# A change to a kernel

A Trainium2 kernel in raw Bass. Each change is traced through the code before it is run; then its result is given, and at the end why.

## The inputs

From the reference program:

~~~python
D_MODEL = 1024
BATCH = 1
SEQ = 512
DEPTH = 1
DEC_BATCH = 8
DEC_SEQ = 8
PAST_LEN = 4096
PAGE_SIZE = 128
BRANCH_W = 512
CHUNK = 128
GM_GROUPS = 8
GM_HD = BRANCH_W // GM_GROUPS
RW_HEADS = 8
RW_HD = BRANCH_W // RW_HEADS
RW_W_LORA = 64
RW_A_LORA = 64
RW_G_LORA = 128
RW_COLS = 3 * BRANCH_W + RW_W_LORA + RW_A_LORA + RW_G_LORA
XA_HEADS = 4
XA_HD = BRANCH_W // XA_HEADS
N_MEM = 256
N_BRANCH = 3
IN_COLS = 2 * BRANCH_W + RW_COLS + BRANCH_W + N_BRANCH * D_MODEL
IN_SPLITS = (BRANCH_W, 2 * BRANCH_W, 2 * BRANCH_W + RW_COLS, 3 * BRANCH_W + RW_COLS)
RW_SPLITS = (BRANCH_W, 2 * BRANCH_W, 3 * BRANCH_W, 3 * BRANCH_W + RW_W_LORA,
             3 * BRANCH_W + RW_W_LORA + RW_A_LORA)
N_GROUPS = 4
EXP_PER_GROUP = 8
EXP_TOPK = 2
EXP_FF = 512
RMS_EPS = 1e-6
LN_EPS = 1e-5
GN_EPS = 64e-5
kernel_name = "hybrid_gmlp_rwkv7_memxattn_hiermoe_step"
~~~

The reference program's inputs, by name, type and shape:

~~~text
x_prompt: float32 [1, 512, 1024]
x_sample: float32 [8, 8, 1024]
state_rwkv_S: float32 [1, 8, 8, 64, 64]
state_rwkv_shift: float32 [1, 8, 1792]
cache_mem_k: float32 [1, 8, 256, 4, 128]
cache_mem_v: float32 [1, 8, 256, 4, 128]
mem_prompt: float32 [1, 256, 1024]
norm1_g: float32 [1, 1024]
w_in: float32 [1, 1024, 6400]
gate_b: float32 [1, 3072]
gm_ln_g: float32 [1, 512]
gm_ln_b: float32 [1, 512]
gm_ws: float32 [1, 8, 128, 128]
gm_bs: float32 [1, 8, 128]
rw_mu: float32 [1, 1792]
rw_w0: float32 [1, 512]
rw_w2: float32 [1, 64, 512]
rw_a0: float32 [1, 512]
rw_a2: float32 [1, 64, 512]
rw_g2: float32 [1, 128, 512]
rw_k_k: float32 [1, 512]
rw_k_a: float32 [1, 512]
rw_r_k: float32 [1, 8, 64]
rw_lnx_g: float32 [1, 512]
rw_lnx_b: float32 [1, 512]
xa_wk: float32 [1, 1024, 512]
xa_wv: float32 [1, 1024, 512]
w_branch: float32 [1, 3, 512, 1024]
w_out: float32 [1, 1024, 1024]
norm2_g: float32 [1, 1024]
rg_w: float32 [1, 1024, 4]
rg_b: float32 [1, 4]
re_w: float32 [1, 4, 1024, 8]
re_b: float32 [1, 4, 8]
e_wg: float32 [1, 4, 8, 1024, 512]
e_wu: float32 [1, 4, 8, 1024, 512]
e_wd: float32 [1, 4, 8, 512, 1024]
final_g: float32 [1024]
~~~

## The kernel

This version passes the check below. Parts that the changes do not touch are left out, as marked.

~~~python
from contextlib import ExitStack
import concourse.bass as bass
import concourse.mybir as mybir
import numpy as np
from concourse.alu_op_type import AluOpType as ALU
ACT = mybir.ActivationFunctionType
AX = mybir.AxisListType
F32 = mybir.dt.float32
F32R = mybir.dt.float32r
I32 = mybir.dt.int32
U32 = mybir.dt.uint32
D = 1024
KD = D // 128
SEQ = 512
DB, DS = 8, 8
NS = DB * DS
# ... lines 17 to 19 left out
TILES = [(128 * t, 128) for t in range(SEQ // 128)] + [(SEQ, NS)]
C = 64
# ... lines 22 to 30 left out
EX = NG * NE
FF = 512
CAP = 64
# ... lines 34 to 37 left out
RMS_EPS, LN_EPS, GN_EPS = 1e-6, 1e-5, 64e-5
# ... lines 39 to 45 left out
class Steps:
    def __init__(self, sem, names, ahead=0):
        self.sem, self.names, self.at, self.ahead = sem, list(names), {}, ahead
        self.next = 0
        for n, name in enumerate(self.names):
            assert name not in self.at, name
            self.at[name] = n + 1
    def done(self, instruction, name):
        assert self.names[self.next % len(self.names)] == name, (self.names[self.next % len(self.names)], name)
        self.next += 1
        instruction.then_inc(self.sem, 1)
    def wait(self, engine, name, i=0):
        value = i * len(self.names) + (self.ahead * len(self.names) + self.at[name])
        if isinstance(i, int):
            engine.wait_ge(self.sem, value)
        else:
            await_round(engine, self.sem, value)
    def before(self, engine, name, i):
        await_round(engine, self.sem, i * len(self.names) + ((self.ahead - 1) * len(self.names) + self.at[name]))
class Sequence:
    def __init__(self, engine, sem):
        self.engine, self.sem, self.base, self.n = engine, sem, 0, 0
# ... lines 68 to 80 left out
    def add(kind, src, width, parts, tiles=KD):
        step = width // parts
        for p in range(parts):
            n = sum(u[0] == kind for u in units)
            units.append((kind, n, src, p * step, (p + 1) * step, tiles))
# ... lines 86 to 103 left out
def build(nc, x_prompt, x_sample, state_rwkv_S, state_rwkv_shift, cache_mem_k, cache_mem_v, mem_prompt,
# ... lines 105 to 110 left out
    with ctx:
# ... lines 112 to 122 left out
        def sem(name):
            return ctx.enter_context(nc.semaphore(name))
        banks8 = ctx.enter_context(nc.psum_tensor("bank", [128, 8, 512], F32))
        psum = [banks8[:, b, :] for b in range(8)]
        def pair(u, m):
            return banks8[:, 4 * (u % 2) + 2 * m:4 * (u % 2) + 2 * m + 2, :]
        def prompt_of(u, m):
            return pair(u, m)[:, :, 0:256]
        def rwkv_pair(u, m):
            n = 2 * ((2 * u + m) % 3)
            return banks8[:, n:n + 2, :]
        def sample_of(u, m):
            return pair(u, m)[:, 1, 256:256 + NS]
        def two(ap):
            return ap.rearrange("p (a n) -> p a n", a=2)
        ident = sb("ident", [128, 128])
        i64 = sb("i64", [128, 64])
        ones = sb("ones", [128, 128])
        before = sb("before", [128, 128])
# ... lines 142 to 150 left out
        bs_s = sb("bs_s", [NS, GG])
        ssq = sb("ssq", [128, 8])
        rstd = sb("rstd", [128, 8])
# ... lines 154 to 187 left out
        mix = [sb(f"mix{n}", [128, NT], F32, spare_at + 2304 * n) for n in range(2)]
# ... lines 189 to 192 left out
        sq = [sb(f"sq{b}", [128, NT], F32, z + 2304 * b) for b in range(NB)]
# ... lines 194 to 222 left out
        wsn = sb("wsn", [NS, GG, NS], F32, z3 + 28672)
        wst = sb("wst", [NS, GG, NS], F32, z3 + 30720)
# ... lines 225 to 249 left out
        xsm = sb("xsm", [128, KD, 2 * NS], F32R, z + 18432)
# ... lines 251 to 255 left out
        msm = sb("msm", [128, KD, 2 * NS], F32R, spare_at + 18432)
# ... lines 257 to 265 left out
        iota_i = sb("iota_i", [128, CAP], I32, z + 25344)
        iota_f = sb("iota_f", [128, CAP], F32, z + 25600)
        far = sb("far", [128, SPAN * CAP * EX // 128], I32, z + 25856)
# ... lines 269 to 299 left out
        place1 = route_tile("place1", [128, 2 * 5, CAP])
# ... lines 301 to 305 left out
        sg = sb("sg", [CAP, FF], F32, z3 + 45056)
        h2 = sb("h2", [CAP, FF], F32, z3 + 47104)
        ht = [sb(f"ht{n}", [128, 4, CAP], F32, z3 + 49152 + 1024 * n) for n in range(2)]
        yh = sb("yh", [128, 2, 512], F32R, z3 + 36864)
        yl = sb("yl", [128, 2, 512], F32R, z3 + 51200)
        wse = [sb("wse0", [128, NT], F32R, z3 + 55296), sb("wse1", [128, NT], F32R, z + 18432 + 320)]
# ... lines 312 to 315 left out
        cs = route_tile("cs", [128, EX])
# ... lines 317 to 333 left out
        ig = route_tile("ig", [128, 1], U32)
        is_ = route_tile("is_", [128, 1], U32)
        g2x = route_tile("g2x", [128, 2, 4])
        assert cu <= 229368, cu
        fgb = sb("fgb", [128, D], F32, xnh_at + 32768)
# ... lines 339 to 344 stand in the diff
        xn2_rows = xn2_d.rearrange("t (a d) -> (t a) d", a=2)
        y_rows = y_d.rearrange("t (a d) -> (t a) d", a=2)
        tab_d = nc.dram_tensor("token_lists", (SPAN * CAP * EX, 1), I32, kind="Internal").ap()
        units = unit_plan()
        RWKV_UNITS = 7
# ... lines 350 to 363 left out
        Steps.constant = consts_ready
# ... lines 365 to 378 left out
        act_n1 = Steps(sem("act_n1"), ["table", ("sq", 0), ("root", 0), ("sq", 1), ("root", 1)] + both("hi", 0)
                       + [("sq", 2), ("root", 2)] + both("hi", 1) + [("sq", 3), ("root", 3)] + both("hi", 2) + [("sq", 4), ("root", 4)]
                       + both("hi", 3) + both("hi", 4) + ["par", "bs"])
        dve_n1 = Steps(sem("dve_n1"), ["clear", ("xn", 0), ("xn", 1)] + both("lo", 0) + [("xn", 2)] + both("lo", 1) + [("xn", 3)] + both("lo", 2)
# ... lines 383 to 390 left out
        act_r = Steps(sem("act_r"), [("t", 12), ("t", 13), "tanh", "gd"] + ZA[0:2] + [("t", 4), ("t", 5)] + ZA[2:6]
                      + [("sq", 0), ("sq", 1), ("t", 6), ("t", 7)] + ZA[6:8] + [("sq", 2), ("sq", 3), "root"]
                      + [("t", 0), ("t", 1)] + [("e1", b) for b in range(NB)] + [("t", 2), ("t", 3)] + [("m", b) for b in range(NB)]
                      + [("e3", b) for b in range(NB)] + [("t", b) for b in range(8, 12)] + [("row", n) for n in range(4)])
        dve_r = Steps(sem("dve_r"), ["prev"] + [("mixed", b) for b in MIX[0:6]] + [("sum", b) for b in range(NB)] + ["floor", "norm"]
                      + [("kkn", 0), ("b0", 0), ("kkn", 1), ("b0", 1), ("mixed", 0), ("kkn", 2), ("b0", 2), ("mixed", 1)]
                      + [("kkn", 3), ("b0", 3), ("mixed", 2), ("mixed", 3)] + [(w, b) for w in ("kf", "rk") for b in range(NB)]
                      + [("done", b) for b in range(NB)] + ["ends", "last"] + [("mixed", b) for b in range(8, 12)])
        pool_r = Steps(sem("pool_r"), [("last", b) for b in MIX])
        SMP = NC
        PAIRS = [(SMP, 0), (1, 2), (3, 4), (5, 6), (7,)]
# ... lines 402 to 431 left out
        pe_gn = Steps(sem("pe_gn"), [("mean", 0), ("bonus", 0), ("var", 0), ("bonus", 1), ("scale", 0), ("g", 0),
                                     ("mean", 1), ("bonus", 2), ("mean", 2), ("var", 1), ("var", 2), ("g", 1),
                                     ("scale", 1), ("scale", 2), ("g", 2)])
        act_gn = Steps(sem("act_gn"), [("sq", 0), ("root", 0), ("affine", 0), ("sq", 1), ("sq", 2), "xsm", "roots",
# ... lines 436 to 441 left out
        def states_of(a, h):
            return banks8[64 * a:64 * a + 64, 6:8, :].rearrange("p x (t q n) -> p q x t n", q=2, n=HD)[:, h]
# ... lines 444 to 477 left out
        act_o = Steps(sem("act_o"), [(w, c, t) for c in range(OUTS) for w, t in
                                     [("sq", 0), ("sq", 1), ("ht", 0), ("sq", 2), ("ht", 1), ("sq", 3), ("ht", 2), ("ht", 3),
                                      ("sq", 4), ("ht", 4)]])
        dve_o = Steps(sem("dve_o"), ["wr"] + [x for c in range(OUTS) for x in [("h", c, t) for t in range(5)] + ([("lg", c)] if c < OUTS - 1 else [])])
        pe_t = Steps(sem("pe_t"), ["pos", "lists", "codes", "weights"])
        mixed, added = sem("mixed"), sem("added")
# ... lines 484 to 498 stand in the diff
        wgu = [w[0].rearrange("g e (k p c) f -> (g e) p k (c f)", k=2, c=4) for w in (e_wg, e_wu)]
        wdn = e_wd[0].rearrange("g e (k p c) d -> (g e) p k (c d)", k=2, c=2)
        def moe_sp(sp):
            def load(e, n, halves=(0, 1)):
                slot = (3 * e + n) % NSLOT
# ... lines 504 to 507 left out
            sp.dma_start(fgb[:, :], final_g.rearrange("(a d) -> a d", a=1).to_broadcast([128, D])).then_inc(fg_loaded, 16)
# ... lines 509 to 521 left out
            for e in range(3, EX + 1):
                if e < EX:
                    for f in range(2):
                        pe_m.wait(sp, ("gu" if f else "gh", e - 3))
                        load(e, 0, (f,))
                        load(e, 1, (f,))
                if e > 3:
                    pe_m.wait(sp, ("d", e - 4))
                    load(e - 1, 2)
            pe_m.wait(sp, ("d", EX - 3))
            general_sp(sp)
            for t in range(4):
                dve_f.wait(sp, ("y", t))
                sp.dma_start(y_prompt[0, 128 * t:128 * t + 128, :], h[:, t, :]).then_inc(stored, 16)
            dve_f.wait(sp, ("y", 4))
            sp.dma_start(y_sample.rearrange("b t d -> (b t) d"), h[0:NS, 4, :]).then_inc(stored, 16)
# ... lines 538 to 553 left out
        def rows_step(pe, c, n):
            for what, i in ROWS_STEPS[n]:
                t = OUT_ORDER[i]
                tn = TILES[t][1]
                if what == "turn":
                    dve_o.wait(pe, ("h", c, i))
                    if i >= 2:
                        act_o.wait(pe, ("ht", c, i - 2))
                    for k in range(4):
                        d = 512 * c + 128 * k
                        mm = pe.transpose(psum[1 + i % 2][:, 128 * k:128 * k + tn], h[0:tn, t, d:d + 128], ident[0:tn, 0:tn])
                    pe_o.done(mm, ("turn", c, i))
                else:
                    if i == 0:
                        dve_o.wait(pe, ("lg", c - 1) if c else "wr")
                    act_o.wait(pe, ("ht", c, i))
# ... lines 570 to 573 left out
        def out_act(act, c):
            if c == 0:
                dve_o.wait(act, "wr")
                act.activation(rstd[:, 7:8], ones[:, 0:1], ACT.Sqrt)
            def square(i):
                t = OUT_ORDER[i]
                tn = TILES[t][1]
                dve_o.wait(act, ("h", c, i))
                if i or c:
                    act_o.wait(act, ("sq", c, i - 1) if i else ("sq", c - 1, 4))
                act_o.done(act.activation(sqj[0:tn, :], h[0:tn, t, 512 * c:512 * c + 512], ACT.Square,
                                          accum_out=ssqp[0:tn, c, t:t + 1]), ("sq", c, i))
            def turned(i):
                tn = TILES[OUT_ORDER[i]][1]
# ... lines 588 to 592 left out
                act_o.done(act.activation(hT[:, i % 2, :, 0:tn], psum[1 + i % 2][:, :].rearrange("p (k n) -> p k n", n=128)[:, :, 0:tn],
                                          ACT.Copy), ("ht", c, i))
# ... lines 595 to 604 left out
        def out_dve(dve, c):
            cols = slice(512 * c, 512 * c + 512)
            for i, t in enumerate(OUT_ORDER):
                tn = TILES[t][1]
# ... lines 609 to 612 left out
                hv = h[0:tn, t, cols]
                part = psum[WIDE_BANK["out"][t]]
                add = dve.tensor_tensor(hv, hv, part[0:tn, :], ALU.add)
                if t == 4:
                    add.then_inc(samples_in, 1)
                    dve.wait_ge(samples_in, c + 1)
                    add = dve.tensor_tensor(hv, hv, part[NS:2 * NS, :], ALU.add)
                dve_o.done(add, ("h", c, i))
            if c < OUTS - 1:
                pe_o.wait(dve, ("logits", c, 4))
                dve.tensor_copy(lg[:, 0:4, :], psum[3][:, 0:4 * 36].rearrange("p (t n) -> p t n", n=36))
                dve_o.done(dve.tensor_copy(lg[0:NS, 4, :], psum[3][0:NS, 4 * 36:5 * 36]), ("lg", 0))
            else:
                dve.memset(lg8[:, :, :], -1e30)
                dve_t.done(dve.memset(sel[:, :, :], 0.0), "clear")
                act_o.wait(dve, ("sq", c, 4))
                dve_o.wait(dve, "wr")
                dve_t.done(dve.tensor_reduce(ssq[:, 0:5], ssqp[:, :, :].rearrange("p c t -> p t c"), AX.X, ALU.add), "sumsq")
                dve_t.wait(dve, "sumsq")
                dve_t.done(dve.tensor_scalar(ssq[:, 0:5], ssq[:, 0:5], 1.0 / D, RMS_EPS, ALU.mult, ALU.add), "ms")
# ... lines 633 to 635 left out
        def moe_pe(pe):
# ... lines 637 to 641 left out
            pe.matmul(places, before[:, :], sel[:, :, :], start=True, stop=False, skip_group_check=True)
            for o in range(5):
                mm = pe.matmul(places[:, o + 1:6, :], ones[:, :], sel[:, o, :].unsqueeze(1).to_broadcast([128, 5 - o, EX]),
                               start=False, stop=(o == 4), skip_group_check=True)
# ... lines 646 to 648 left out
            for n in range(10):
                tn = TILES[n % 5][1]
# ... lines 651 to 655 left out
            for i in range(2):
                for t, (_, tn) in enumerate(TILES):
                    to = psum[6 - 2 * i][:, 128 * t:128 * t + tn] if t < 4 else psum[5][:, 64 * i:64 * i + 64]
                    mm = pe.matmul(to, code12[0:tn, i, t:t + 1].to_broadcast([tn, 128]), ident[0:tn, 0:tn], start=True, stop=True)
# ... lines 660 to 663 left out
            for n in range(10):
                tn = TILES[n % 5][1]
                for p in (0, 64):
                    mm = pe.matmul(psum[HT_BANK][p:p + 64, 0:EX], place1[0:tn, n, :], cw[0:tn, n, :], start=(n == 0), stop=(n == 9))
            pe_t.done(mm, "weights")
            def turn_in(e):
                pe.wait_ge(gathered[e % 2], 16 * (e // 2 + 1))
# ... lines 671 to 691 stand in the diff
                    dve_e.wait(pe, ("h", e - 1))
                for k in range(KD):
                    if k % 4 == 0:
                        for n in range(2):
                            pe.wait_ge(eslot_loaded[(3 * e + n) % NSLOT][k // 4], 16 * ((3 * e + n) // NSLOT + 1))
# ... lines 697 to 709 stand in the diff
                pe_m.done(mm, ("d", e))
            def turn_h(e):
                dve_e.wait(pe, ("h", e))
                if e >= 1:
                    dve_e.wait(pe, ("ht", e - 1))
                for f in range(4):
                    mm = pe.transpose(psum[HT_BANK][:, CAP * f:CAP * f + CAP], h2[:, 256 * (f // 2) + f % 2:256 * (f // 2) + 256:2], ident[0:CAP, 0:CAP])
                pe_m.done(mm, ("ht", e))
            turn_in(0)
            for e in range(EX):
                gate_up(e)
                if e + 1 < EX:
                    dve_e.wait(pe, ("xs", e))
                    turn_in(e + 1)
# ... lines 724 to 733 stand in the diff
            dve_t.wait(act, "rstd")
            dve_o.wait(act, ("h", OUTS - 1, 4))
            for t, (t0, tn) in enumerate(TILES):
                act_t.done(act.activation(x2[0:tn, t, :], h[0:tn, t, :], ACT.Identity, scale=rstd[0:tn, t:t + 1]), ("x2", t))
            for t, (t0, tn) in enumerate(TILES):
                act_t.wait(act, ("x2", t))
                act.dma_start(xn2_d[t0:t0 + tn, :], x2[0:tn, t, :]).then_inc(x2_stored, 16)
# ... lines 741 to 747 left out
            act_t.done(act.activation(vsel[:, :, SEQ:NT], psum[5][:, 0:2 * NS].rearrange("p (i n) -> p i n", i=2), ACT.Copy), "codes")
            for e in range(EX + 1):
                if e < EX:
                    pe_m.wait(act, ("gu", e))
                    if e >= 1:
                        dve_e.wait(act, ("h", e - 1))
                    act_e.done(act.activation(sg[:, :], psum[0][64:128, :], ACT.Silu), ("silu", e))
                if e == EX - 1:
                    act_e.wait(act, ("silu", e))
                    act.activation(rstd[:, 5:6], ones[:, 0:1], ACT.Sqrt)
                if e:
                    pe_m.wait(act, ("d", e - 1))
                    if e % 2 and e >= 3:
# ... lines 761 to 774 stand in the diff
        def moe_dve(dve, seq):
            act_t.wait(dve, "root")
            dve_t.done(dve.reciprocal(rstd[:, 0:5], rstd[:, 0:5]), "rstd")
            dve_t.wait(dve, "rstd")
            pe_o.wait(dve, ("logits", OUTS - 1, 4))
# ... lines 780 to 786 left out
            seq(dve.tensor_tensor(lg[0:NS, 4, :], lg[0:NS, 4, :], psum[3][0:NS, 4 * n36:5 * n36], ALU.add))
            seq(dve.tensor_tensor(lg[:, :, :], lg[:, :, :], wide(rstd[:, 0:5], n36), ALU.mult))
# ... lines 789 to 816 left out
            dve_t.done(dve.tensor_tensor(sel[0:NS, 4, :], oh12[0:NS, 0, 4, :], oh12[0:NS, 1, 4, :], ALU.add), "sel")
# ... lines 818 to 825 left out
            dve.tensor_scalar(turn12[:, 2, :, :], turn12[:, 0, :, :], float(CAP - 1), None, ALU.mult)
# ... lines 827 to 834 left out
            dve_t.done(dve.tensor_tensor(place1[:, :, :], iota_f[:, :].unsqueeze(1).to_broadcast([128, 10, CAP]),
                                         row12[:, :, :].rearrange("p k t -> p (k t)").unsqueeze(2).to_broadcast([128, 10, CAP]),
# ... lines 837 to 858 left out
            seq(dve.tensor_scalar(pcode_i[:, :], pcode_i[:, :], CAP * EX - 1, None, ALU.bitwise_and))
            for r in range(2):
                rows_ = slice(64 * r, 64 * r + 64)
                for n in range(2):
                    last = dve.tensor_copy(pcode[rows_, n, :], pcode_i[rows_, r ^ n:EX:2])
            seq(last)
            pe_t.wait(dve, "weights")
            seq(dve.tensor_copy(cs[:, :], psum[HT_BANK][:, 0:EX]))
            def normed(to):
                return dve.tensor_tensor(to[:, :, :].rearrange("p c (f n) -> p c f n", n=CAP),
                                         psum[XG_BANK][:, :].rearrange("p (c f n) -> p c f n", c=4, n=CAP),
                                         g2x[:, :, :].rearrange("p f c -> p c f").unsqueeze(3).to_broadcast([128, 4, 2, CAP]), ALU.mult)
            def evacuate(e):
                pe_m.wait(dve, ("t", e))
                if e >= 2:
                    pe_m.wait(dve, ("gu", e - 2))
                dve_e.done(normed(xs[e % 2]), ("xs", e))
            def choose(i):
                if i >= 1:
                    dve.wait_ge(mixed, 5 * i)
                for c in range(2):
                    last = dve.tensor_scalar(wse[c][:, :], vsel[:, 0, :], pcode[:, c, i:i + 1], None, ALU.is_equal)
                seq(last)
                for c in range(2):
                    last = dve.scalar_tensor_tensor(wse[c][:, :], vsel[:, 1, :], pcode[:, c, i:i + 1], wse[c][:, :], ALU.is_equal, ALU.add)
                dve_e.done(last, ("chosen", i))
            def add(i, t):
                tn = TILES[t][1]
                n = 5 * i + t
                bank = MIX_BANK[n % 2]
                if t == 0 and i:
                    dve.wait_ge(added, n)
                dve.wait_ge(mixed, n + 1)
                hv = h[0:tn, t, :].rearrange("p (c n) -> p c n", c=2)
                dve.tensor_tensor(hv, hv, banks8[0:tn, bank:bank + 2, :], ALU.add).then_inc(added, 1)
            evacuate(0)
            act_t.wait(dve, "codes")
            for e in range(EX + 1):
                if e >= 3 and e % 2:
                    for t in range(5):
                        add(e // 2 - 1, t)
                if e < EX:
                    act_e.wait(dve, ("silu", e))
                    if e >= 1:
                        pe_m.wait(dve, ("ht", e - 1))
# ... lines 904 to 938 stand in the diff
            pool.iota(iota_i[:, :], [[1, CAP]], base=0, channel_multiplier=0)
            pool.iota(val[:, :, :], [[1, 2], [256, 5]], base=0, channel_multiplier=2)
            pool_t.done(pool.memset(far[:, :], NOWHERE), "far")
            pool.wait_ge(unit_used, len(units))
            pool.iota(pcode_i[:, :], [[1, EX]], base=0, channel_multiplier=EX)
# ... lines 944 to 947 left out
            act_o.wait(pool, ("sq", OUTS - 1, 4))
# ... lines 949 to 952 left out
            def gather(e):
                if e >= 2:
                    pe_m.wait(pool, ("t", e - 2))
                pool.indirect_dma_start(xg[e % 2][:, :], None, xn2_rows, bass.IndirectOffsetOnAxis(il[:, e:e + 1].bitcast(U32), 0),
                                        bounds_check=2 * NT - 1, oob_is_err=False).then_inc(gathered[e % 2], 16)
            for e in range(EX):
                gather(e)
            general_pool(pool, seq)
        more_loaded, more_gathered, more_scattered = sem("more_loaded"), sem("more_gathered"), sem("more_scattered")
        pe_n = Steps(sem("pe_n"), ["t", "gu", "ht", "y"])
        act_n = Steps(sem("act_n"), ["silu", "ht"])
# ... lines 964 to 966 left out
        zeros = slots[3][:, 0:D]
        def some_overflow(engine):
            return engine.value_load(most_i[0:1, 0:1], min_val=0, max_val=NT) > CAP
        def general_sp(sp):
            with sp.If(some_overflow(sp)):
                dve_l.wait(sp, "zeros")
                for n in range(2 * NT // 128):
                    sp.dma_start(y_d[128 * n:128 * n + 128, :], zeros).then_inc(zeroed, 16)
                sp.wait_ge(listed, 160)
                for p in (0, 64):
                    sp.dma_start(tab[p:p + 64, :, :], tab_d.rearrange("(j s e) a -> s j (e a)", j=SPAN, s=CAP)).then_inc(tab_loaded, 16)
                with sp.Fori(0, EX) as e:
                    for n in range(3):
                        src = (wgu[n] if n < 2 else wdn)[bass.ds(e, 1)].rearrange("a p k f -> (a p) k f")
                        sp.dma_start(slots[n][:, :].rearrange("p (k n) -> p k n", k=2), src).then_inc(more_loaded, 16)
                    pe_n.wait(sp, "y", MORE * e + (MORE - 1))
                sp.wait_ge(more_scattered, 16 * EX * MORE)
                for t, (t0, tn) in enumerate(TILES):
# ... lines 985 to 991 stand in the diff
                        await_round(pe, more_gathered, 16 * r + 16)
                        for c in range(4):
                            mm = pe.transpose(psum[5][:, 128 * c:128 * c + 128], xg[0][:, c:512:4], ident[:, :])
                        pe_n.done(mm, "t")
                        await_round(pe, more_loaded, 48 * e + 48)
# ... lines 997 to 999 left out
                        for f in range(4):
                            mm = pe.transpose(psum[3][:, CAP * f:CAP * f + CAP], h2[:, 256 * (f // 2) + f % 2:256 * (f // 2) + 256:2], ident[0:CAP, 0:CAP])
                        pe_n.done(mm, "ht")
                        act_n.wait(pe, "ht", r)
                        pe_n.done(expert_out(pe, psum[4], ht[0], slots[2]), "y")
                dve_n.wait(pe, "y", EX * MORE - 1)
        def general_act(act):
            with act.If(some_overflow(act)):
                with act.Fori(0, EX) as e:
                    with act.Fori(0, MORE) as j:
                        r = MORE * e + j
                        pe_n.wait(act, "gu", r)
# ... lines 1012 to 1021 stand in the diff
                dve_l.done(dve.tensor_scalar(igt[:, :, :], igt[:, :, :], 1, None, ALU.logical_shift_left), "gather0")
                dve_l.done(dve.tensor_scalar(ist[:, :, :], tab[:, :, :], 1, None, ALU.logical_shift_left), "scatter0")
                dve_l.wait(dve, "scatter0")
                dve_l.done(dve.tensor_scalar(igt[64:128, :, :], igt[64:128, :, :], 1, None, ALU.bitwise_or), "gather")
                dve_l.done(dve.tensor_scalar(ist[64:128, :, :], ist[64:128, :, :], 1, None, ALU.bitwise_or), "scatter")
                with dve.Fori(0, EX) as e:
                    with dve.Fori(0, MORE) as j:
                        r = MORE * e + j
                        pe_n.wait(dve, "t", r)
                        dve_n.done(dve.tensor_tensor(xs[0][:, :, :].rearrange("p c (f n) -> p c f n", n=CAP),
                                                     psum[5][:, :].rearrange("p (c f n) -> p c f n", c=4, n=CAP),
                                                     g2x[:, :, :].rearrange("p f c -> p c f").unsqueeze(3).to_broadcast([128, 4, 2, CAP]), ALU.mult), "xs")
                        act_n.wait(dve, "silu", r)
# ... lines 1035 to 1037 left out
                dve.wait_ge(yb_loaded, 16 * 5)
                for t, (_, tn) in enumerate(TILES):
                    for k in range(2):
                        if k:
                            dve_l.wait(dve, ("more", t, 0))
# ... lines 1043 to 1048 stand in the diff
            with pool.If(some_overflow(pool)):
                for k in range(2):
                    for t, (_, tn) in enumerate(TILES):
                        pool.indirect_dma_start(tab_d, bass.IndirectOffsetOnAxis(addr[0:tn, k, t:t + 1], 0), val[0:tn, k, t:t + 1], None)\
                            .then_inc(listed, 16)
                dve_l.wait(pool, "scatter")
# ... lines 1055 to 1070 left out
        def _(sp):
# ... lines 1072 to 1102 left out
            sp.dma_start(x_sb[0:NS, 4, :], x_sample.rearrange("b t d -> (b t) d")).then_inc(x_loaded[4], 16)
# ... lines 1104 to 1149 left out
            store(gmlp_v_out[0].rearrange("b t w -> (b t) w"), vg[0:NS, 4, :])
# ... lines 1151 to 1190 left out
            sp.dma_start(h[0:NS, 4, :], x_sample.rearrange("b t d -> (b t) d")).then_inc(x2_loaded, 16)
            moe_sp(sp)
        @block.tensor
        def _(pe):
            def unit(u, between=None, parts=(0, 1)):
# ... lines 1196 to 1230 left out
                elif kind in ("u", "v", "out"):
# ... lines 1232 to 1235 left out
                    for i, t in enumerate(order):
                        t0, tn = TILES[t]
# ... lines 1238 to 1258 left out
                        for k in range(4):
                            x_h, x_l = hi_[:, 4 * half + k, t0:t0 + tn], lo_[:, 4 * half + k, t0:t0 + tn]
# ... lines 1261 to 1307 left out
            def turn_tile(t):
                dve_n1.wait(pe, ("xn", t))
                t0, tn = TILES[t]
# ... lines 1311 to 1350 left out
            def decay_or_rate(n):
                w, b = ZA[n]
                if n == 0:
                    dve_r.wait(pe, "prev")
                    act_r.wait(pe, "tanh")
                    dve_r.wait(pe, ("mixed", 12))
# ... lines 1357 to 1362 left out
            def norms():
                act_r.wait(pe, ("sq", NB - 1))
# ... lines 1365 to 1480 left out
            def turn_vb(c):
                n = TURNS.index(("vb", c))
                if c == SMP:
                    dve_st.wait(pe, "bw")
                    dve_r.wait(pe, ("mixed", 11))
# ... lines 1486 to 1500 left out
            def turn_pair(w, it):
# ... lines 1502 to 1507 left out
                t0, tn = C * PAIRS[it][0], C * len(PAIRS[it])
                for b in range(NB):
                    rows_ = bb[:, b, t0:t0 + tn] if w == "b" else pt[:, (2 * NB if w == "v" else NB) + b, t0:t0 + tn]
# ... lines 1511 to 1567 left out
            def sample_y(bank):
                for b, q in each_head():
                    mm = pe.matmul(head(bank, q, b), us_t[q, b, :], sx[set_of[SMP]][q, 0, b, :], start=False, stop=True,
                                   skip_group_check=True)
# ... lines 1572 to 1603 left out
            def gn_var(part, bank, tiles, tn):
                act_gn.wait(pe, ("sq", part))
# ... lines 1606 to 1627 left out
            for it in range(ROUNDS):
# ... lines 1629 to 1631 left out
                for n in range(6):
# ... lines 1633 to 1707 left out
                    if it == 4:
# ... lines 1709 to 1715 left out
                        elif n == 2:
                            dve_gn.wait(pe, ("bv", 0))
                            act_gn.wait(pe, ("sq", 0))
# ... lines 1719 to 1940 left out
        def _(act):
# ... lines 1942 to 1948 left out
            dve_n1.wait(act, "clear")
            act_n1.done(act.activation(rstd[:, 6:7], rstd[:, 7:8], ACT.Sqrt), "table")
            def root(t):
# ... lines 1952 to 1954 left out
                act_n1.wait(act, ("sq", t))
                act_n1.done(act.activation(rstd[:, t:t + 1], ssq[:, t:t + 1], ACT.Sqrt, bias=rstd[:, 7:8], scale=1.0 / D), ("root", t))
            def high(t):
                t0, tn = TILES[t]
# ... lines 1959 to 1978 left out
            def keep(b):
                n = MIX.index(b)
                if n >= 2:
                    dve_r.wait(act, ("mixed", MIX[n - 2]))
# ... lines 1983 to 1994 left out
            def square(b):
                dve_r.wait(act, ("mixed", NB + b))
                act_r.done(act.activation(sq[b][:, :], pt[:, NB + b, 0:NT], ACT.Square, scale=par[:, P_KK + b:P_KK + b + 1]), ("sq", b))
            for u in range(RWKV_UNITS):
# ... lines 1999 to 2005 left out
                if u == 0:
                    dve_r.wait(act, ("mixed", 12))
                    act_r.done(act.activation(pt[0:64, 12, 0:NT], pt[0:64, 12, 0:NT], ACT.Tanh), "tanh")
                    dve_r.wait(act, ("mixed", 13))
# ... lines 2010 to 2032 left out
                elif u == 4:
                    for b in range(NB):
                        dve_r.wait(act, ("b0", b))
                        act_r.done(act.activation(aa[b][:, :], aa[b][:, :], ACT.Identity, bias=par[:, P_OK + b:P_OK + b + 1],
                                                  scale=par[:, P_KA + b:P_KA + b + 1]), ("m", b))
# ... lines 2038 to 2199 left out
            def exps(name, rows, n, bank):
                dve_x.wait(act, ("max", name) if name is not None else "smax")
# ... lines 2202 to 2250 left out
            for u in range(first_unit["merge"], first_unit["out"]):
# ... lines 2252 to 2262 left out
                if b == 2:
                    dve_evac.wait(act, u)
                    act.activation(msm[:, d, 0:NS], mt[:, d, SEQ:NT], ACT.Copy).then_inc(samples_hi, 1)
# ... lines 2266 to 2271 left out
        def _(dve):
# ... lines 2273 to 2287 left out
            def rest(t):
                t0, tn = TILES[t]
# ... lines 2290 to 2316 left out
            def mixed(b):
# ... lines 2318 to 2354 left out
                    dve_r.done(dve.tensor_tensor(bb[:, b, :], bb[:, b, :], sig[b][:, :], ALU.mult), ("done", b))
# ... lines 2356 to 2479 left out
            for it in range(ROUNDS):
# ... lines 2481 to 2485 left out
                for n in range(6):
# ... lines 2487 to 2519 left out
                    if it == 4:
# ... lines 2521 to 2533 left out
                        elif n == 4:
                            pe_gn.wait(dve, ("bonus", 1))
                            dve_gn.done(dve.tensor_tensor(late_rows(1, gbv[1][:, :, :]), late_banks(1, 4), values(1), ALU.mult), ("bv", 1))
                            pe_gn.wait(dve, ("scale", 0))
# ... lines 2538 to 2540 left out
                            dve_gn.done(dve.tensor_tensor(o0, o0, g0_rows(gbv[0]), ALU.add), ("add", 0))
# ... lines 2542 to 2561 left out
            for part, bank in ((1, 0), (2, 2)):
                pe_gn.wait(dve, ("scale", part))
# ... lines 2564 to 2566 left out
                dve_gn.done(dve.tensor_tensor(o_late[part], o_late[part], late_rows(part, gbv[part][:, :, :]), ALU.add), ("add", part))
# ... lines 2568 to 2671 left out
            for u in range(first_unit["merge"], first_unit["out"]):
# ... lines 2673 to 2687 left out
                if b == 2:
# ... lines 2689 to 2691 left out
                    dve.tensor_tensor(msm[:, d, NS:2 * NS], mt[:, d, SEQ:NT], msm[:, d, 0:NS].bitcast(F32), ALU.subtract).then_inc(samples_lo, 1)
# ... lines 2693 to 2744 left out
                pool_r.done(pool.tensor_copy(ends_p[:, b, :], pt[:, b, SEQ:585:9]), ("last", b))
# ... lines 2746 to 2780 left out
~~~

## The check

Each version is built for the chip and then run in the instruction-level simulator with its race detector on. The run must end, and the outputs must be finite and agree with the reference within bounds. A version can fail by a data race, a semaphore race, a deadlock, NaN or inf, wrong values, a read of memory that it has not written, or a refusal by the build. The simulator fills memory that was never written with NaN and refuses most reads of bytes that still belong to an earlier tile.

## Change 1, to the kernel above

~~~diff
--- before.py
+++ after.py
@@ -339,6 +339,8 @@
         yb = [slots[6][:, 0:2048], slots[6][:, 2048:4096], slots[7][:, 0:2048], slots[7][:, 2048:4096], slots[8][:, 0:2048]]
         XG_BANK, HT_BANK, Y_BANK = 1, 2, 3
         MIX_BANK = [4, 6]
+        SUM_BANK = [6, 4, 0, 2]
+        MIX_AFTER = {1: (0, 1), 4: (2, 3), 7: (4,)}
         sqx = sb("sqx", [128, D], F32, z3 + 20480 + 8192)
         xn2_d = nc.dram_tensor("normed_tokens", (NT, D), F32, kind="Internal").ap()
         y_d = nc.dram_tensor("expert_outputs", (2 * NT, D), F32, kind="Internal").ap()
@@ -484,15 +486,15 @@
         TWO = EX // 2
         act_t = Steps(sem("act_t"), ["root"] + [("x2", t) for t in range(5)] + ["exp_g", "exp_e", "codes"])
         dve_t = Steps(sem("dve_t"), ["clear", "sumsq", "ms", "rstd", "lg", "dg", "sel", "places", "rows", "code", "lists", "addr", "de", "c12", "cw"])
-        dve_l = Steps(sem("dve_l"), ["zeros", "even", "gather0", "scatter0", "gather", "scatter"] + [("more", t, k) for t in range(5) for k in range(2)])
+        dve_l = Steps(sem("dve_l"), ["zeros", "saved", "even", "gather0", "scatter0", "gather", "scatter"] + [("more", t, k) for t in range(5) for k in range(2)] + ["restored"])
         pool_t = Steps(sem("pool_t"), ["far", "rows", "xg"])
         pe_m = Steps(sem("pe_m"), [x for e in range(EX + 1) for x in
                                    ([("t", 0)] if e == 0 else []) + ([("gh", e), ("gu", e)] if e < EX else []) + ([("t", e + 1)] if e + 1 < EX else [])
                                    + ([("d", e - 1)] if e else []) + ([("ht", e)] if e < EX else [])])
-        act_e = Steps(sem("act_e"), [x for e in range(EX + 1) for x in ([("silu", e)] if e < EX else []) + ([("yh", e - 1)] if e else [])])
+        act_e = Steps(sem("act_e"), [x for e in range(EX + 1) for x in ([("silu", e)] if e < EX else []) + ([("yh", e - 1, r) for r in range(2)] if e else [])])
         dve_e = Steps(sem("dve_e"), [x for e in range(EX + 1) for x in ([("xs", 0)] if e == 0 else [])
                                      + ([("h", e)] if e < EX else []) + ([("xs", e + 1)] if e + 1 < EX else [])
-                                     + ([("yl", e - 1)] if e else []) + ([("ht", e)] if e < EX else [])
+                                     + ([("ht", e)] if e < EX else []) + ([("yl", e - 1)] if e else [])
                                      + ([("chosen", e // 2)] if e % 2 else [])])
         act_f = Steps(sem("act_f"), [x for t in range(5) for x in [("sq", t), ("root", t)]])
         dve_f = Steps(sem("dve_f"), ["clear"] + [x for t in range(5) for x in (("inverse", t), ("y", t))])
@@ -671,21 +673,24 @@
                 for c in range(4):
                     mm = pe.transpose(psum[XG_BANK][:, 128 * c:128 * c + 128], xg[e % 2][:, c:512:4], ident[:, :])
                 pe_m.done(mm, ("t", e))
+            def mix_tile(t, bank, y, start, stop):
+                t0, tn = TILES[t]
+                for c in range(2):
+                    mm = pe.matmul(psum[bank + c][0:tn, :], wse[c][:, t0:t0 + tn], y[:, c, :], start=start, stop=stop, skip_group_check=True)
+                return mm
             def mix(i, t):
-                t0, tn = TILES[t]
                 n = 5 * i + t
                 if t == 0:
                     dve_e.wait(pe, ("chosen", i))
-                    act_e.wait(pe, ("yh", 2 * i + 1))
+                    dve_e.wait(pe, ("yl", 2 * i + 1))
                 if n >= 2:
                     pe.wait_ge(added, n - 1)
-                for y in (yh, yl):
-                    if t == 0 and y is yl:
-                        dve_e.wait(pe, ("yl", 2 * i + 1))
-                    for c in range(2):
-                        mm = pe.matmul(psum[MIX_BANK[n % 2] + c][0:tn, :], wse[c][:, t0:t0 + tn], y[:, c, :],
-                                       start=(y is yh), stop=(y is yl))
-                mm.then_inc(mixed, 1)
+                mix_tile(t, MIX_BANK[n % 2], yh, True, False)
+                mix_tile(t, MIX_BANK[n % 2], yl, False, True).then_inc(mixed, 1)
+            def sum_rows(t):
+                for c in range(2):
+                    mm = pe.matmul(psum[SUM_BANK[t] + c][:, :], ident[:, :], h[:, t, 512 * c:512 * c + 512], start=True, stop=False,
+                                   skip_group_check=True)
             def gate_up(e):
                 dve_e.wait(pe, ("xs", e))
                 if e >= 1:
@@ -697,13 +702,13 @@
                     mm = expert_in(pe, psum[0], xs[e % 2], slots[3 * e % NSLOT], slots[(3 * e + 1) % NSLOT], range(k, k + 1))
                     if k % 4 == 3:
                         pe_m.done(mm, ("gu" if k == 7 else "gh", e))
-                    if e >= 3 and e % 2 and 2 <= k <= 6:
-                        mix(e // 2 - 1, k - 2)
+                    if e >= 3 and e % 2:
+                        for t in MIX_AFTER.get(k, ()):
+                            mix(e // 2 - 1, t)
             def down(e):
                 dve_e.wait(pe, ("ht", e))
                 if e >= 1:
                     dve_e.wait(pe, ("yl", e - 1))
-                    act_e.wait(pe, ("yh", e - 1))
                 for f in range(2):
                     pe.wait_ge(eslot_loaded[(3 * e + 2) % NSLOT][f], 16 * ((3 * e + 2) // NSLOT + 1))
                     mm = expert_out(pe, psum[Y_BANK], ht[e % 2], slots[(3 * e + 2) % NSLOT], range(2 * f, 2 * f + 2), e % 2)
@@ -724,10 +729,26 @@
                 if e:
                     down(e - 1)
                 turn_h(e)
+            pe.wait_ge(added, 5 * TWO - 5)
+            sum_rows(0)
+            sum_rows(1)
+            sum_rows(2)
             down(EX - 1)
-            for t in range(5):
-                mix(TWO - 1, t)
+            dve_e.wait(pe, ("chosen", TWO - 1))
+            for r in range(2):
+                act_e.wait(pe, ("yh", EX - 1, r))
+            for t in range(3):
+                mix_tile(t, SUM_BANK[t], yh, False, False)
+            dve_e.wait(pe, ("yl", EX - 1))
+            for t in range(3):
+                mix_tile(t, SUM_BANK[t], yl, False, True).then_inc(mixed, 1)
+            sum_rows(3)
+            mix_tile(3, SUM_BANK[3], yh, False, False)
+            mix_tile(3, SUM_BANK[3], yl, False, True).then_inc(mixed, 1)
             general_pe(pe)
+            dve_f.wait(pe, ("y", 0))
+            mix_tile(4, SUM_BANK[0], yh, True, False)
+            mix_tile(4, SUM_BANK[0], yl, False, True).then_inc(mixed, 1)
         def moe_act(act, seq):
             dve_t.wait(act, "ms")
             act_t.done(act.activation(rstd[:, 0:5], ssq[:, 0:5], ACT.Sqrt), "root")
@@ -761,14 +782,19 @@
                         act.wait_ge(mixed, 5 * (e // 2))
                     for r in range(2):
                         rows_ = slice(64 * r, 64 * r + 64)
-                        last = act.activation(yh[rows_, r ^ (e - 1) % 2, :], psum[Y_BANK][rows_, :], ACT.Copy, scale=cs[rows_, e - 1:e])
-                    act_e.done(last, ("yh", e - 1))
+                        act_e.done(act.activation(yh[rows_, r ^ (e - 1) % 2, :], psum[Y_BANK][rows_, :], ACT.Copy, scale=cs[rows_, e - 1:e]),
+                                   ("yh", e - 1, r))
             general_act(act)
             for t, (_, tn) in enumerate(TILES):
-                act.wait_ge(added, 5 * TWO - 4 + t)
+                if t < 4:
+                    act.wait_ge(mixed, 5 * TWO - 4 + t)
+                    total = banks8[:, SUM_BANK[t]:SUM_BANK[t] + 2, :].rearrange("p c n -> p (c n)")
+                else:
+                    act.wait_ge(added, 5 * TWO - 4)
+                    total = h[0:tn, t, :]
                 if t >= 1:
                     act_f.wait(act, ("sq", t - 1))
-                act_f.done(act.activation(sqx[0:tn, :], h[0:tn, t, :], ACT.Square, accum_out=ssq[0:tn, t:t + 1]), ("sq", t))
+                act_f.done(act.activation(sqx[0:tn, :], total, ACT.Square, accum_out=ssq[0:tn, t:t + 1]), ("sq", t))
                 act_f.wait(act, ("sq", t))
                 act_f.done(act.activation(rstd[0:tn, t:t + 1], ssq[0:tn, t:t + 1], ACT.Sqrt, bias=rstd[0:tn, 6:7], scale=1.0 / D),
                            ("root", t))
@@ -904,35 +930,39 @@
                     dve_e.done(dve.tensor_tensor(h2[:, :], sg[:, :], psum[0][0:64, :], ALU.mult), ("h", e))
                 if e + 1 < EX:
                     evacuate(e + 1)
+                if e < EX:
+                    pe_m.wait(dve, ("ht", e))
+                    if e >= 2:
+                        pe_m.wait(dve, ("d", e - 2))
+                    dve_e.done(dve.tensor_copy(ht[e % 2][:, :, :], psum[HT_BANK][:, 0:256].rearrange("p (f n) -> p f n", n=CAP)), ("ht", e))
                 if e:
-                    act_e.wait(dve, ("yh", e - 1))
                     for r in range(2):
+                        act_e.wait(dve, ("yh", e - 1, r))
                         rows_ = slice(64 * r, 64 * r + 64)
                         c = r ^ (e - 1) % 2
                         last = dve.scalar_tensor_tensor(yl[rows_, c, :], psum[Y_BANK][rows_, :], cs[rows_, e - 1:e], yh[rows_, c, :],
                                                         ALU.mult, ALU.subtract)
                     dve_e.done(last, ("yl", e - 1))
-                if e < EX:
-                    pe_m.wait(dve, ("ht", e))
-                    if e >= 2:
-                        pe_m.wait(dve, ("d", e - 2))
-                    dve_e.done(dve.tensor_copy(ht[e % 2][:, :, :], psum[HT_BANK][:, 0:256].rearrange("p (f n) -> p f n", n=CAP)), ("ht", e))
                 if e % 2:
                     choose(e // 2)
             dve_f.done(dve.memset(rstd[:, 6:7], RMS_EPS), "clear")
             dve.wait_ge(fg_loaded, 16)
-            for t in range(5):
-                add(TWO - 1, t)
             general_dve(dve)
             def final(t):
                 tn = TILES[t][1]
                 act_f.wait(dve, ("root", t))
                 dve_f.done(dve.reciprocal(rstd[0:tn, t:t + 1], rstd[0:tn, t:t + 1]), ("inverse", t))
                 dve_f.wait(dve, ("inverse", t))
-                dve_f.done(dve.scalar_tensor_tensor(h[0:tn, t, :], h[0:tn, t, :], rstd[0:tn, t:t + 1], fgb[0:tn, :],
+                total = h[0:tn, t, :] if t == 4 else banks8[:, SUM_BANK[t]:SUM_BANK[t] + 2, :].rearrange("p c n -> p (c n)")
+                dve_f.done(dve.scalar_tensor_tensor(h[0:tn, t, :], total, rstd[0:tn, t:t + 1], fgb[0:tn, :],
                                                     ALU.mult, ALU.mult), ("y", t))
-            for t in range(5):
+            for t in range(4):
                 final(t)
+                if t == 1:
+                    dve.wait_ge(mixed, 5 * TWO)
+                    hv = h[0:NS, 4, :].rearrange("p (c n) -> p c n", c=2)
+                    dve.tensor_tensor(hv, hv, banks8[0:NS, SUM_BANK[0]:SUM_BANK[0] + 2, :], ALU.add).then_inc(added, 1)
+            final(4)
         def moe_pool(pool, seq):
             act_m.wait(pool, ("oh", 2))
             dve_m.wait(pool, ("ol", 2))
@@ -985,7 +1015,7 @@
                     sp.dma_start(yb[t][0:tn, :], y_d.rearrange("(n k) d -> n (k d)", k=2)[t0:t0 + tn, :]).then_inc(yb_loaded, 16)
         def general_pe(pe):
             with pe.If(some_overflow(pe)):
-                pe.wait_ge(added, 5 * TWO)
+                dve_l.wait(pe, "saved")
                 with pe.Fori(0, EX) as e:
                     with pe.Fori(0, MORE) as j:
                         r = MORE * e + j
@@ -1012,10 +1042,14 @@
                         act_n.done(act.activation(sg[:, :], psum[1][64:128, :], ACT.Silu), "silu")
                         pe_n.wait(act, "ht", r)
                         act_n.done(act.activation(ht[0][:, :, :], psum[3][:, 0:256].rearrange("p (f n) -> p f n", n=CAP), ACT.Copy), "ht")
-                dve_l.wait(act, ("more", 4, 1))
+                dve_l.wait(act, "restored")
         def general_dve(dve):
             with dve.If(some_overflow(dve)):
                 dve_l.done(dve.memset(zeros, 0.0), "zeros")
+                dve.wait_ge(mixed, 5 * TWO - 1)
+                for t in range(4):
+                    last = dve.tensor_copy(h[:, t, :], banks8[:, SUM_BANK[t]:SUM_BANK[t] + 2, :].rearrange("p c n -> p (c n)"))
+                dve_l.done(last, "saved")
                 dve.wait_ge(tab_loaded, 32)
                 dve_l.done(dve.tensor_scalar(igt[:, :, :], tab[:, :, :], 1, None, ALU.logical_shift_right), "even")
                 dve_l.wait(dve, "even")
@@ -1043,6 +1077,10 @@
                         dve_l.done(dve.scalar_tensor_tensor(h[0:tn, t, :], yb[t][0:tn, D * k:D * k + D], c12[0:tn, k, t:t + 1], h[0:tn, t, :],
                                                             ALU.mult, ALU.add), ("more", t, k))
                 dve_l.wait(dve, ("more", 4, 1))
+                for t in range(4):
+                    last = dve.tensor_copy(banks8[:, SUM_BANK[t]:SUM_BANK[t] + 2, :].rearrange("p c n -> p (c n)"), h[:, t, :])
+                dve_l.done(last, "restored")
+                dve_l.wait(dve, "restored")
         def general_pool(pool, seq):
             dve_t.wait(pool, "addr")
             pool.wait_ge(far_stored, 16)
~~~

### Trace

1. Hunks in order.
 - New constants: `SUM_BANK = [6, 4, 0, 2]` (bank pairs 6-7, 4-5, 0-1, 2-3) and `MIX_AFTER`.
 - Steps lists: `dve_l` gains "saved" and "restored", `act_e` has yh per row half, and `dve_e` has ht before yl.
 - PE: `mix` is rewritten over `mix_tile`, `sum_rows` is new, and `down` loses its yh wait.
 - PE tail: h goes into PSUM by identity, the last pair's mix accumulates on it, and tile 4 goes through bank 6 after `("y", 0)`.
 - ACT: yh increments per half. The final loop waits on `mixed` and reads PSUM for t < 4.
 - DVE: ht and yl swap places. The `add(TWO - 1, t)` loop is removed, `final` reads PSUM, and tile 4 is added after `final(1)`.
 - General path: h is saved from and restored to PSUM, with waits altered.

2. Step order. `act_e` names run silu e, yh(e-1,0), yh(e-1,1). ACT issues silu, an uncounted Sqrt at e = EX-1, then r = 0 and r = 1. `dve_e` names run h, xs, ht, yl, chosen, which is the new DVE order. `dve_f` names run clear, then inverse and y for t = 0..4. `final` is called for 0, 1, 2, 3, 4, so its asserts hold.

3. Does the ht/yl swap make a cycle? DVE trip e waits pe_m `("ht", e)`. PE posts that after `down(e - 1)`, which waits ht(e-1) and yl(e-2), both from DVE trip e-1. After ht, DVE waits yh(e-1, r), and ACT needs only d(e-1) plus, at odd e, `mixed >= 5*(e//2)`. For e = 3 that is 5, posted in `gate_up(3)`, which precedes `down(2)`. At e = EX-1 = 31 it is 75, posted in `gate_up(31)`. The mix in `gate_up(3)` needs chosen(0) (DVE trip 1) and yl(1) (DVE trip 2), and neither depends on gate_up(3). The chain goes forward only.

4. `MIX_AFTER` runs tiles 0, 1 after k = 1, tiles 2, 3 after k = 4 and tile 4 after k = 7: five per pair, in order. n = 2 waits `added >= 1`. DVE adds at the start of the same trip, before it needs silu(e), so tile 4 placed after "gu" blocks nobody.

5. Bank 3 without the yh wait in `down`. PE waits yl(e-1). The DVE op that posts it runs after `act_e.wait(dve, ("yh", e - 1, r))` for both halves, so ACT's reads are ordered through DVE. New overlap: ACT's r = 1 reads partitions 64-127 while DVE's r = 0 reads 0-63 of bank 3. The Trainium skill's PSUM page says different quadrants of one bank may be accessed together; these are quadrants 2-3 against 0-1.

6. PE tail, banks. `pe.wait_ge(added, 5 * TWO - 5)` is 75 with TWO = 16. DVE trips 3, 5, ..., 31 give 15 pairs of 5, which is 75, so mix banks 4-7 are drained and h is up to date. Bank 0 was last read by silu and h(EX-1), and `turn_h(EX-1)` waited h(EX-1). Bank 1 was last read by xs(EX-1), awaited in gate_up. `sum_rows(3)` into 2-3 comes after ht(EX-1), awaited in `down`, and after yl(EX-1). `sum_rows` starts each bank with start=True over 128 rows. Later start=False matmuls add where bits are set, so the sum h + yh + yl forms. Each group owns its banks.

7. Counts. After 75, `mixed` becomes 76, 77, 78 for t = 0..2, 79 for t = 3 and 80 for t = 4. ACT waits 76 + t, which matches. `added` gets one more increment: 76 = 5*TWO-4, which ACT waits for t = 4. `final(0)` and `final(1)` come first, PE's tile 4 waits y(0), DVE waits 80, adds, and ACT's t = 4 follows. No cycle. Bank 6 is rewritten after y(0), which follows ACT's sq(0) and DVE's read.

8. Operand rules. `final` has one PSUM tensor (total) and an SBUF one (fgb), within the limit of one PSUM input. ACT reads two adjacent banks as one 1024-element row, 4 KiB per partition. DVE overwrites h tile t after PE read it in `sum_rows`, ordered by mixed and root. These hold.

9. Waits that went with the removed `add(TWO - 1, t)` loop. DVE code after its main loop is `dve_f.done(dve.memset(rstd[:, 6:7], RMS_EPS), "clear")`, then the fg wait, and formerly the adds. ACT's root reads `bias=rstd[0:tn, 6:7]`. Formerly ACT waited `added >= 5*TWO-4+t`, posted by adds that stand after the memset on DVE, so the memset was ordered before root(0). Now who orders it?

10. For t = 0 ACT's waits are `act.wait_ge(mixed, 76)` and then its own ("sq", 0). mixed = 76 comes from PE, whose last DVE waits are chosen(15) and `dve_e.wait(pe, ("yl", EX - 1))`. yl(31) is posted in DVE trip e = 32, the last of the loop, by an instruction issued before the memset. So 76 says nothing about the memset. For t = 1..3, ACT waits 77..79 from the same PE stretch, again with no later DVE wait. PE's `dve_f.wait(pe, ("y", 0))` comes only after 79. Only t = 4 is covered, by `added`.

11. Could another ACT wait cover it? The final loop is printed whole and has no `dve_f` wait. `general_act` waits "restored" only inside the overflow branch. An earlier left-out ACT line cannot wait "clear": those stand before "codes", and DVE reaches the memset only after its loop, which needs codes. So the write of column 6 and the reads by root(0) to root(3) have no order. By time the memset is short and sq(0) covers 1024 elements, so the value is likely right, yet no semaphore says so. If ACT did read early it would use the old column 6 from the first norm's "table" activation.

12. General path: "saved" waits mixed 79, PE waits "saved" before reusing banks 1, 3, 4, 5, and "restored" is awaited by ACT. Whether the branch is taken is not shown.

13. Ranking: bank, count and step-order suspicions close. The open item is `rstd[:, 6:7]`, DVE memset against ACT root(0), unordered on every schedule because the ordering add was removed. The forecast is that the race detector reports this as a data race.

Verdict before the run: it fails with a data race (chance of passing: 14 in 100).

### Result

The version failed with a data race.

~~~text
RaceCondition: Single-core race (core 0)
READ(rstd_63) without proper synchronization with prior op WRITE(rstd_63) which is DVE instruction #946, but this READ is only synchronized with DVE instructions through #945.
Prior Instruction I-12184 : DVE Memset out=[dt.float32@rstd_63_set+6:[[8, 128], [1, 1]]] mode=Const constant=897988541  update:S[dve_f]++1
Current Instruction I-10252 : ACT Activation wait:S[act_f]>=1 out=[dt.float32@rstd_63_set:[[8, 128], [1, 1]]] in=[dt.float32@ssq_62_set:[[8, 128], [1, 1]], dt.float32@rstd_63_set+6:[[8, 128], [1, 1]], 0.0009765625, 0] func=ActivationFunctionType.Sqrt  update:S[act_f]++1
~~~

## Trying a fix

Steps 9 to 11 found this: I-12184, DVE #946, is the "clear" memset of `rstd[:, 6:7]`; I-10252 is the first ACT root, ordered only through #945. A repair must give ACT `dve_f` "clear" before that root; restoring adds would undo the change.

~~~diff
--- before.py
+++ after.py
@@ -786,4 +786,5 @@
                                    ("yh", e - 1, r))
             general_act(act)
+            dve_f.wait(act, "clear")
             for t, (_, tn) in enumerate(TILES):
                 if t < 4:
~~~

One wait for `dve_f` at 1 orders the memset before all five roots. DVE posts "clear" before waiting for anything from the final ACT loop, so no cycle forms; the next increment, inverse 0, follows root 0. No step name or count changes. Tile 4's add is ordered after earlier adds through PE's wait for 75. The remaining risk is a hidden fault in the PSUM sums or the overflow path, mainly in left-out lines. Chance of passing: 87 in 100.

The patched version passed the check.

The run confirms that waiting for "clear" before ACT's final loop orders the roots, and shows no second fault in the simulator; the patched version was not run on a chip. It cures the fault and keeps the change; tile 0's Square now waits too, though only the root reads column 6. "A repair must give ACT `dve_f` "clear"" is too strong: by reading, the memset issued before yl(31) would be covered by mixed 76.

## Why change 1 failed

The deciding rule is that engines synchronize only through semaphores, as the Trainium skill's page "Trainium Architecture — The Big Picture" states. Before the change, ACT's wait on `added` at `5 * TWO - 4 + t` was met only by DVE adds issued after the memset, so it protected the column as well as h.

A chip enforces no order either, but the memset is short and a 1024-element Square precedes root(0), so a wrong value there is unlikely; not run.

The trace in hindsight. The forecast was right. Steps 9 and 10 decided it: they named the lost `added` ordering and yl(31) as the last DVE instruction that ACT's wait covered.

Step 13's "unordered on every schedule" is too wide: where the overflow branch is taken, ACT waits for "restored", which DVE posts after the memset, so the roots are ordered there. The fault is in the run that skips the branch.

Step 3's conclusion holds, but its "ACT needs only d(e-1) plus, at odd e," leaves out waits: for e < EX ACT's queue first waits `("gu", e)`, and for e >= 1 `("h", e - 1)`, ahead of that; at e = 31 also its own silu(31). gu(e) precedes d(e-1) on PE and h(e-1) belongs to an earlier DVE trip, and for e < EX DVE waits silu(e) earlier in the same trip, so those waits are met by the time it waits yh(e-1, r) and no cycle follows.

The other counts recompute: 15 pairs, 75, 76 to 80. Steps 11 and 12 lean partly on left-out lines. The patched version keeps the swapped ht/yl order, bank sums and tile-4 handshake, so those doubts are settled for the simulator only; the overflow branch may not have run.

To carry over. When a change removes instructions whose semaphore another engine waits on, list every earlier read and write that this wait also ordered, on the same engine or through that engine's own waits, such as a constant set by a memset, and find what now orders each one that still needs it.
